# A change to a kernel

A Trainium2 kernel in raw Bass. Each change is traced through the code before it is run; then its result is given, and at the end why.

## The inputs

From the reference program:

~~~python
D_MODEL = 1024
BATCH = 1
SEQ = 512
DEPTH = 1
N_MEM = 256
EPS = 1e-6
GLA_HEADS = 4
GLA_DK = D_MODEL // (2 * GLA_HEADS)
GLA_DV = D_MODEL // GLA_HEADS
GLA_RANK = 16
GLA_GATE_NORM = 16.0
GLA_CHUNK = 64
DSA_HEADS = 8
DSA_KV_HEADS = 2
DSA_HD = D_MODEL // DSA_HEADS
IDX_HEADS = 8
IDX_DIM = 64
TOPK_MAX = 256
Q_BLOCK = 128
REL_BUCKETS = 32
REL_MAX_DIST = 128
X_HEADS = 4
X_HD = D_MODEL // X_HEADS
N_BRANCH = 3
SPLIT_SIZES = (
    GLA_HEADS * GLA_DK,
    GLA_HEADS * GLA_DK,
    GLA_HEADS * GLA_DV,
    GLA_RANK,
    GLA_HEADS * GLA_DV,
    DSA_HEADS * DSA_HD,
    DSA_KV_HEADS * DSA_HD,
    DSA_KV_HEADS * DSA_HD,
    IDX_HEADS * IDX_DIM,
    IDX_DIM,
    IDX_HEADS,
    DSA_HEADS * DSA_HD,
    X_HEADS * X_HD,
    X_HEADS * X_HD,
    N_BRANCH * D_MODEL,
)
W_IN_COLS = 11352
DEPTH_2 = 2
N_A_LAYERS = DEPTH_2 // 2
N_B_LAYERS = DEPTH_2 - N_A_LAYERS
HEAD_DIM = 64
ROPE_THETA = 10000.0
MLSTM_HEADS = 4
MLSTM_DQK = MLSTM_DV // 2
MLSTM_CHUNK = 64
def setup_inputs(seed=0):
    out = dict(first_inputs(seed))
    for name, value in second_inputs(seed + 1).items():
        if name != "x":
            out[name + "_2"] = value
    return out
def setup_inputs(seed=0):
    import zlib
    import numpy as np
    out = dict(_drawn_inputs(seed))
    spreads = {}
    factors = {'g_mem': 5.444,
     'g_mem_2': 3.64,
     'sinks_b_2': 27.334,
     'b_gla_a': 3.147,
     'g_gla': 2.872,
     'g_mlstm_out_2': 3.06,
     'g_kv_2': 8.0}
    for name, (base, spread) in spreads.items():
        noise = np.random.default_rng([zlib.crc32(name.encode()), seed]).standard_normal(out[name].shape)
        drawn = base * np.exp(spread * noise) if base else spread * noise
        out[name] = __import__('jax').numpy.asarray(drawn.astype(out[name].dtype))
    for name, factor in factors.items():
        out[name] = (out[name] * factor).astype(out[name].dtype)
    return out
~~~

## The kernel

This version passes the check below. Parts that the changes do not touch are left out, as marked.

~~~python
import math
from contextlib import ExitStack
import numpy as np
import concourse.bass as bass
from concourse import mybir
F32 = mybir.dt.float32
F32R = mybir.dt.float32r
I32 = mybir.dt.int32
U32 = mybir.dt.uint32
ALU = mybir.AluOpType
ACT = mybir.ActivationFunctionType
AX = mybir.AxisListType
P = 128
D = 1024
T = 512
NT = T // P
KT = D // P
C = 256
M = 256
# ... lines 20 to 26 left out
ML_H, ML_DK, ML_DV = 4, 96, 192
SOFTCAP = 15.0
SW_H, SW_KV, SW_HD = 12, 4, 64
MEM_H, MEM_HD = 4, 64
# ... lines 31 to 41 left out
V_PRE, V_MEM, V_GLA, V_MIX0, V_FFN0, V_KV, V_MIX1, V_FFN1, V_MEM0, V_MEM1 = (
# ... lines 43 to 57 left out
def slots():
    out = []
    def full(w, col, r0=0, rt=KT, n=C):
        out.append([(w, r0, rt, col, n, 0)])
    def run(w, col, n, **k):
        for c in range(0, n, C):
            full(w, col + c, **k)
# ... lines 65 to 84 left out
    for c in range(4):
        full("w_in", O_GATES + 2 * D + C * c)
        full("w_x_out", C * c)
# ... lines 88 to 98 stand in the diff
            for c in range(3):
                out.append([("w_in_b", 0, KT, 64 * SWA_ORDER[4 * c + i], 64, 64 * i) for i in range(4)])
            full("w_in_b", 768)
# ... lines 102 to 112 left out
class Waits:
    def __init__(self, eng, chain):
        self.eng, self.chain, self.at, self.links = eng, chain, {}, 0
    def next(self, sem, by=1):
        self.at[sem.name] = self.at.get(sem.name, 0) + by
        self.eng.wait_ge(sem, self.at[sem.name])
    def link(self, instruction):
        self.links += 1
        instruction.then_inc(self.chain, 1)
        self.eng.wait_ge(self.chain, self.links)
def build(nc, stream, x_in, mem_in, mem2_in, consts, cols, gposts, wup, gmlb, pos_in, line, out):
    ctx = ExitStack()
    with ctx:
# ... lines 126 to 129 left out
            def place(tensor, at, shape, dt=F32):
                with ExitStack() as inner:
                    if at:
                        inner.enter_context(nc.sbuf_tensor(f"before_{tensor}", [P, int(at * 256)], F32))
                    return inner.enter_context(nc.sbuf_tensor(tensor, shape, dt))
# ... lines 135 to 140 left out
        K = sb("K", [P, K_ALL])
        V = sb("V", [P, V_COLS])
        gpost = sb("gpost", [P, D])
        small = sb("small", [P, 512])
        place, close = region("H", 32)
# ... lines 146 to 152 stand in the diff
        close()
        place, close = region("XR", 16)
        X = place("X", 0, [P, NT, D])
# ... lines 156 to 159 left out
        place, close = region("R", 99)
        yhi = place("yhi", 0, [P, KT, T], F32R)
        ylo = place("ylo", 16, [P, KT, T], F32R)
        merged = place("merged", 32, [P, KT, T])
        dhi = place("dhi", 64, [P, KT, T], F32R)
        dlo = place("dlo", 80, [P, KT, T], F32R)
        diag = place("diag", 88, [P, NT, P])
        mdiag = place("mdiag", 90, [P, 2, P])
        junk1 = place("junk1", 0, [P, NT, C])
        junk2 = place("junk2", 92, [P, NT, C])
        o_mix = place("o_mix", 48, [P, NT, D])
        ztmp = place("ztmp", 48, [P, 2, T])
        gsig = place("gsig", 52, [P, 2, T])
# ... lines 173 to 199 left out
        mk = place("mk", 64, [P, 8, M])
        mv = place("mv", 72, [P, 2, D])
        xo = place("xo", 80, [P, 8, T])
# ... lines 203 to 210 stand in the diff
        mv2 = place("mv2", 79, [P, 2, M])
        lq = place("lq", 32, [P, ML_H, T])
        lk = place("lk", 40, [P, ML_H, T])
        lv = place("lv", 48, [P, NT, ML_H, ML_DV + 1])
        lo = place("lo", 61, [P, NT, 768])
        mq = place("mq", 73, [P, 2, T])
# ... lines 217 to 235 stand in the diff
        slg = place("slg", 89, [P, 2, NT, C])
        spt = place("spt", 81, [P, 7, P])
        cs = place("cs", 97, [P, 2, NT, 32])
# ... lines 239 to 243 left out
        PS = ctx.enter_context(nc.psum_tensor("PS", [P, 8, 512], F32))
        def col(tensor, a, n=1):
            return tensor[:, a:a + n]
        ident = K[:, K_ID:K_ID + P]
        u64 = K[:, K_U64:K_U64 + P]
        u128 = K[:, K_U128:K_U128 + P]
# ... lines 250 to 252 left out
        lcm = K[:, K_LCM:K_LCM + P]
# ... lines 254 to 256 left out
        epsc = K[:, K_EPS:K_EPS + 1]
        ss = small[:, 0:16]
        root = small[:, 16:32]
# ... lines 260 to 266 left out
        lgt = small[:, 136:168].rearrange("p (t g) -> p t g", t=NT)
        lex = small[:, 184:200].rearrange("p (t h) -> p t h", t=NT)
        lgf = small[:, 200:216].rearrange("p (t h) -> p t h", t=NT)
        bi = small[:, 216:280].rearrange("p (s j h) -> p s j h", s=4, j=4)
        rstd16 = small[:, 280:296]
# ... lines 272 to 274 left out
        posf = small[:, 312:316]
        posi = small[:, 316:320].bitcast(I32)
        lden = small[:, 320:324]
# ... lines 278 to 286 stand in the diff
            return S[name]
        raw_ready = [sem(f"raw_ready{p}") for p in range(2)]
# ... lines 289 to 291 left out
        pair_free = [sem(f"pair_free{p}") for p in range(2)]
# ... lines 293 to 309 left out
        def _(pe):
# ... lines 311 to 321 left out
            def gemm_features(hi, lo, groups=(0, P), tokens=T, arrival=None):
                nonlocal n, m
                slot_begin()
                p = n % 2
                for g, c in enumerate(groups):
                    for k in range(KT):
                        if arrival and g == 0:
                            arrival(k)
                        last = three(PS[:, 2 * (m % 2) + g, 0:tokens], k, KT,
                                     (whi[:, p, k, c:c + P], wlo[:, p, k, c:c + P]), (hi[:, k, :], lo[:, k, :]))
                last.then_inc(slot_used[p], 1)
                n, m = n + 1, m + 1
            def gemm_tokens(hi, lo, width=C, tiles=NT, arrival=None):
                nonlocal n, m
                slot_begin()
                p = n % 2
                for t in range(tiles):
                    out_ = PS[:, 2 * (m % 2) + t // 2, (t % 2) * C:(t % 2) * C + width]
                    for k in range(KT):
                        if arrival and t == 0:
                            arrival(k)
                        last = three(out_, k, KT, (hi[:, k, t * P:t * P + P], lo[:, k, t * P:t * P + P]),
                                     (whi[:, p, k, 0:width], wlo[:, p, k, 0:width]))
                last.then_inc(slot_used[p], 1)
                n, m = n + 1, m + 1
# ... lines 347 to 352 stand in the diff
                for t in range(tiles):
                    w.next(ready)
                    for k in range(KT):
                        last = nc.tensor.matmul(PS[:, k, t * P:t * P + P], src[:, t, k * P:k * P + P], diagonals[:, t, :],
                                                start=True, stop=True)
                        if t == tiles - 1:
                            last.then_inc(S["norm_turned"], 1)
                w.next(S["hlo_ready"], 4)
            def normed(k):
# ... lines 362 to 588 left out
                        n += 1
                w.next(S["ffo_free"], 2)
# ... lines 591 to 636 stand in the diff
                    w.next(S["y_lo"])
                for t in range(NT):
                    if k == 0:
                        w.next(S["hm_done"])
                    last = nc.tensor.transpose(PS[:, 4 + k % 4, t * P:t * P + P],
                                               hm[:, t].rearrange("p h d -> p (h d)")[:, k * P:k * P + P], ident)
# ... lines 643 to 672 stand in the diff
                for t in range(NT):
                    k0 = max(t - 1, 0) * P
# ... lines 675 to 699 left out
        def _(act):
            w = Waits(act, S["act_chain"])
            n = m = 0
            def copy(out_, in_, scale=1.0, func=ACT.Copy):
                return nc.scalar.activation(out_, in_, func, scale=scale)
# ... lines 705 to 710 left out
            def pair():
                return PS[:, 2 * (m % 2):2 * (m % 2) + 2, :]
            def pair_tokens():
                return pair().rearrange("p b (u c) -> p (b u) c", u=2)
            def taken(instruction):
                nonlocal n, m
                instruction.then_inc(pair_free[m % 2], 1)
                split(n + 2)
                n, m = n + 1, m + 1
            def computed():
                act.wait_ge(slot_used[n % 2], n // 2 + 1)
            def store_features(dst, c, scale=1.0, tokens=T):
                computed()
                taken(copy(dst[:, 2 * c:2 * c + 2, :], pair()[:, :, 0:tokens], scale))
            def store_tokens(dst, c, scale=1.0, tiles=NT, func=ACT.Copy):
                computed()
                taken(copy(dst[:, :, c * C:(c + 1) * C], pair_tokens()[:, 0:tiles, :], scale, func))
            def passed():
                nonlocal n, m
                split(n + 2)
                n, m = n + 1, m + 1
            def row_roots(src, junk, tiles, out_, arrival, signal):
                for t in range(tiles):
                    arrival(t)
                    w.link(nc.scalar.activation(junk[:, t], src[:, t], ACT.Square, accum_out=ss[:, out_ + t:out_ + t + 1]))
                    nc.scalar.activation(root[:, out_ + t:out_ + t + 1], ss[:, out_ + t:out_ + t + 1], ACT.Sqrt, bias=epsc,
                                         scale=1.0 / D).then_inc(S[signal], 1)
            def new_roots(o):
                row_roots(X, o, NT, 4, lambda t: w.next(S["x_new"]), "norm_root")
            def memory_roots(src, junk, loads):
                row_roots(src, junk, 2, 8, lambda t: act.wait_ge(S["mem_loaded"], 16 * loads), "mem_root")
            def upper(gain, hi, ks=range(KT)):
                for k in ks:
                    w.next(S["norm_turned"])
                    copy(hi[:, k, :], PS[:, k, 0:hi.shape[2]], V[:, gain + k:gain + k + 1]).then_inc(S["hhi_ready"], 1)
# ... lines 746 to 756 left out
            def mixed(junk):
                for c in range(4):
                    computed()
# ... lines 760 to 768 stand in the diff
            def z_products(o):
# ... lines 770 to 773 left out
            def output_upper(o, c):
                w.next(S["z_prod"])
                copy(yhi[:, 2 * c:2 * c + 2, :], o[:, 2 * c:2 * c + 2, :]).then_inc(S["y_hi"], 1)
            def merge(last=False):
                for c in range(4):
                    computed()
                    if c:
                        act.wait_ge(pair_free[(m + 1) % 2], (m + 1) // 2)
                    taken(copy(gsig[:, :, :], pair(), func=ACT.Sigmoid))
                    passed()
                    if last:
                        w.next(S["merged_ready"])
                        copy(dhi[:, 2 * c:2 * c + 2, :], merged[:, 2 * c:2 * c + 2, :]).then_inc(S["y_hi"], 1)
# ... lines 787 to 798 left out
            def memory_attention(heads, cross, dst):
                p_, pt_ = (xp, xpt) if cross else (xp2, xpt2)
                def exps(h):
                    for t in range(NT):
                        last = nc.scalar.activation(p_[:, h % 2, t, :],
                                                    PS[:, 2 * (h % 2) + t // 2, (t % 2) * C:(t % 2) * C + C], ACT.Exp,
                                                    bias=nmax[:, h % 2, t:t + 1], accum_out=psum_[:, h % 2, t:t + 1])
# ... lines 806 to 877 left out
            def exps(u):
                L = (u // 4 + 1) * P
                for i in range(2):
                    last = nc.scalar.activation(lg[:, u % 2, i, 0:L], lg[:, u % 2, i, 0:L], ACT.Exp,
                                                bias=nmax[:, u % 2, i:i + 1], accum_out=psum_[:, u % 2, i:i + 1])
# ... lines 883 to 886 left out
            def output(u):
                qt, heads = u // 4, 2 * (u % 4)
# ... lines 889 to 904 left out
            def feed_forward(gain):
# ... lines 906 to 912 left out
                with act.Fori(0, FFT // 2) as i:
                    act.wait_ge(slot_used[sg], i + (kg + 1))
                    copy(fs[:, :, :], PS[:, 2 * pg:2 * pg + 2, :], func=ACT.Silu).then_inc(pair_free[pg], 1)
# ... lines 916 to 931 left out
                o_roots()
# ... lines 933 to 982 stand in the diff
            for ks in (range(4), range(4, KT)):
                split_before = w.at[S["norm_turned"].name] + ks[0]
                upper(V_KV, hhi, ks)
                for i, k in enumerate(ks):
# ... lines 987 to 1006 stand in the diff
                                         accum_out=psum_[:, h % 2, t:t + 1])
                return nc.scalar.activation(esink[:, h % 2, :], nmax[:, h % 2, :], ACT.Exp, bias=V[:, V_SINK + h:V_SINK + h + 1])
# ... lines 1009 to 1019 left out
        def _(dve):
# ... lines 1021 to 1027 left out
            def pair():
                return PS[:, 2 * (m % 2):2 * (m % 2) + 2, :]
            def passed(count=1):
                nonlocal n, m
                for _ in range(count):
                    split(n + 2)
                    n, m = n + 1, m + 1
            def stored():
                for b in range(2):
                    dve.wait_ge(pair_free[b], (m + 1 - b) // 2)
# ... lines 1038 to 1041 left out
            def memory_diagonals():
                for t in range(2):
                    diagonal(t, mdiag, 8, S["mem_root"], S["mdiag_ready"])
            def lower(gain, hi, lo, ks=range(KT)):
                for k in ks:
                    w.next(S["hhi_ready"])
                    V_.scalar_tensor_tensor(lo[:, k, :], PS[:, k, 0:hi.shape[2]], V[:, gain + k:gain + k + 1],
                                            hi[:, k, :], ALU.mult, ALU.subtract).then_inc(S["hlo_ready"], 1)
            def take_output(o, c, banks, free):
                w.next(S["o_sq"])
                if c == 3:
                    V_.tensor_reduce(ss[:, 0:NT], part[:, :, :], AX.X, ALU.add).then_inc(S["o_sum"], 1)
                V_.tensor_tensor(o[:, :, c * C:(c + 1) * C], banks,
                                 gpost[:, c * C:(c + 1) * C].unsqueeze(1).broadcast_to([P, NT, C]), ALU.mult).then_inc(free, 1)
# ... lines 1056 to 1061 left out
            def residual(o, more=True):
                w.next(S["o_root"])
                w.link(V_.reciprocal(rstd[:, 0:NT], root[:, 0:NT]))
                for t in range(NT):
                    V_.scalar_tensor_tensor(X[:, t], o[:, t], rstd[:, t:t + 1], X[:, t], ALU.mult, ALU.add).then_inc(S["x_new"], 1)
                    if more and t:
# ... lines 1068 to 1078 stand in the diff
                    .then_inc(S["y_lo"], 1)
            def z_products(o):
                for c in range(4):
                    oc = o[:, 2 * c:2 * c + 2, :]
                    dve.wait_ge(pair_free[m % 2], m // 2 + 1)
                    V_.tensor_tensor(oc, oc, ztmp[:, :, :], ALU.mult).then_inc(S["z_prod"], 1)
                    passed()
                    output_lower(o, c)
            def merge(branch):
                nonlocal n, m
                for c in range(4):
                    mc = merged[:, 2 * c:2 * c + 2, :]
                    dve.wait_ge(pair_free[m % 2], m // 2 + 1)
                    passed()
                    dve.wait_ge(slot_used[n % 2], n // 2 + 1)
                    if branch == 0:
                        last = V_.tensor_tensor(mc, pair(), gsig[:, :, :], ALU.mult)
                        last.then_inc(pair_free[m % 2], 1)
# ... lines 1097 to 1111 left out
            def attention(units, p, count, peaks, sink=False):
                def scale(u):
# ... lines 1114 to 1257 left out
            def feed_forward(gain, loads, more=True):
# ... lines 1259 to 1264 left out
                with dve.Fori(0, FFT // 2) as i:
# ... lines 1266 to 1276 left out
                    V_.tensor_tensor(wlo[:, su], raw[:, su], whi[:, su], ALU.subtract).then_inc(lo_ready[su], 1)
# ... lines 1278 to 1288 left out
            dve.wait_ge(S["x_again"], 16)
            residual(o_mix)
# ... lines 1291 to 1299 stand in the diff
            w.next(S["gate_abs"])
# ... lines 1301 to 1350 stand in the diff
            for ks in (range(4), range(4, KT)):
# ... lines 1352 to 1362 stand in the diff
                                    inv.unsqueeze(1).broadcast_to([P, NT, 32]), ALU.mult))
            for j in range(2):
# ... lines 1365 to 1368 left out
                w.link(V_.scalar_tensor_tensor(arg, kf, -TURN[2], arg, ALU.mult, ALU.add))
                if j == 0:
# ... lines 1371 to 1395 stand in the diff
                V_.tensor_tensor(slg[:, b, 0, P:C], ps_[:, 0, P:C], swa[:, P:C], ALU.add)
                w.link(V_.tensor_tensor(slg[:, b, 1:NT], ps_[:, 1:NT, :], swa.unsqueeze(1).broadcast_to([P, NT - 1, C]), ALU.add))
# ... lines 1398 to 1407 left out
        def _(pool):
            w = Waits(pool, S["pool_chain"])
            def gain(i):
                if i:
                    pool.wait_ge(S["x_new"], NT * i)
                pool.dma_start(gpost[:, :], gposts[i:i + 1, :].broadcast_to([P, D])).then_inc(S["gpost_loaded"], 16)
            gain(0)
            w.next(S["line_ready"])
            pool.dma_start(bass.AP(line.tensor, 0, [[LINE_HEAD, DSA_H], [LINE + 1, P], [1, 384]]),
                           linet[:, :].unsqueeze(1).broadcast_to([DSA_H, P, 384])).then_inc(S["line_stored"], 16)
# ... lines 1418 to 1427 left out
            pool.dma_start(memx[:, :, :], mem_in.rearrange("(t p) d -> p t d", p=P)).then_inc(S["mem_loaded"], 16)
            gain(1)
            pool.dma_start(memxa[:, :, :], mem2_in.rearrange("(t p) d -> p t d", p=P)).then_inc(S["mem_loaded"], 16)
            pool.dma_start(gmb[:, :], gmlb.broadcast_to([P, 768])).then_inc(S["gml_loaded"], 16)
            gain(2)
            gain(3)
            pool.dma_start(memx[:, :, :], mem2_in.rearrange("(t p) d -> p t d", p=P)).then_inc(S["mem_loaded"], 16)
            gain(4)
        @block.sync
        def _(sp):
            for t in range(NT):
                sp.dma_start(X[:, t, :], x_in[t * P:t * P + P, :]).then_inc(S[f"x_loaded{t}"], 16)
# ... lines 1440 to 1489 left out
        for name, row, tiles, column, width, place in pieces:
# ... lines 1491 to 1493 left out
    for at, v in ((V_PRE, a["g_pre"][0]), (V_MEM, a["g_mem"][0]), (V_GLA, a["g_gla"][0]),
                  (V_MIX0, a["g_mix_pre_2"][0]), (V_FFN0, a["g_ffn_pre_2"][0]), (V_KV, a["g_kv_2"]),
                  (V_MIX1, a["g_mix_pre_2"][1]), (V_FFN1, a["g_ffn_pre_2"][1]),
                  (V_MEM0, a["g_mem_2"][0]), (V_MEM1, a["g_mem_2"][1])):
# ... lines 1498 to 1521 left out
~~~

## The check

Each version is built for the chip and then run in the instruction-level simulator with its race detector on. The run must end, and the outputs must be finite and agree with the reference within bounds. A version can fail by a data race, a semaphore race, a deadlock, NaN or inf, wrong values, a read of memory that it has not written, or a refusal by the build. The simulator fills memory that was never written with NaN and refuses most reads of bytes that still belong to an earlier tile.

## Change 1, to the kernel above

~~~diff
--- before.py
+++ after.py
@@ -88,11 +88,12 @@
     run("w_o", 0, 1024)
     for layer in range(2):
         if layer == 0:
-            for c in range(8):
+            full("w_in_a", 2304, n=8)
+            for c in range(4):
                 full("w_in_a", 192 * c, n=192)
-            run("w_in_a", 1536, 768)
-            full("w_in_a", 2304, n=8)
-            full("w_in_a", 2312)
+            for h in range(ML_H):
+                full("w_in_a", 192 * (4 + h), n=192)
+                full("w_in_a", 1536 + C * h if h < 3 else 2312)
         else:
             full("w_kv", 0)
             full("w_kv", 256)
@@ -146,7 +147,6 @@
         hhi = place("hhi", 0, [P, KT, T], F32R)
         hlo = place("hlo", 16, [P, KT, T], F32R)
         o_ffn = place("o_ffn", 0, [P, NT, D])
-        hm = place("hm", 0, [P, NT, ML_H, ML_DV])
         xp2 = place("xp2", 16, [P, 2, NT, M])
         xpt2 = place("xpt2", 24, [P, 2, T])
         mo = place("mo", 28, [P, 2, T])
@@ -203,8 +203,8 @@
         memx = place("memx", 64, [P, 2, D])
         memxa = place("memxa", 0, [P, 2, D])
         memj = place("memj", 72, [P, 2, D])
-        mhi = place("mhi", 8, [P, KT, M], F32R)
-        mlo = place("mlo", 16, [P, KT, M], F32R)
+        mhi = place("mhi", 0, [P, KT, M], F32R)
+        mlo = place("mlo", 8, [P, KT, M], F32R)
         xp = place("xp", 0, [P, 2, NT, M])
         xpt = place("xpt", 8, [P, 2, T])
         mk2 = place("mk2", 77, [P, 2, M])
@@ -217,19 +217,22 @@
         gT = place("gT", 81, [P, T])
         lw = place("lw", 81, [P, T])
         Lb = place("Lb", 83, [P, ML_H, T])
-        at = place("at", 8, [P, 2, NT, T])
+        at = place("at", 8, [P, NT, T])
+        hm = place("hm", 16, [P, NT, ML_H, ML_DV])
+        yahi = place("yahi", 32, [P, KT, T], F32R)
+        yalo = place("yalo", 0, [P, KT, T], F32R)
         ljunk = place("ljunk", 94, [P, ML_DV])
         gmb = place("gmb", 91, [P, 768])
         bhi = place("bhi", 0, [P, KT, T], F32R)
         blo = place("blo", 16, [P, KT, T], F32R)
         sk = place("sk", 32, [P, NT, C])
         sv = place("sv", 36, [P, NT, C])
-        sq = place("sq", 40, [P, NT, 768])
+        sq = place("sq", 40, [P, 3, NT, C])
         qrT = place("qrT", 40, [P, 6, T])
         mqb = place("mqb", 52, [P, 2, T])
-        ra = place("ra", 56, [P, 768])
-        rb = place("rb", 59, [P, 768])
-        sqr = place("sqr", 62, [P, NT, 768])
+        ra = place("ra", 56, [P, NT, C])
+        rb = place("rb", 92, [P, NT, C])
+        sqr = place("sqr", 62, [P, 3, NT, C])
         so = place("so", 62, [P, 6, T])
         skr = place("skr", 81, [P, NT, C])
         krT = place("krT", 85, [P, 2, T])
@@ -278,9 +281,9 @@
         blast = small[:, 324:332]
         def seen(qt):
             return maskt[:, sum(MASK_COLS[:qt - 1]):sum(MASK_COLS[:qt])]
-        def score_bank(h, s):
-            bank, at_ = ((0, 0), (1, 0), (2, 0), (1, 384))[s]
-            return PS[:, 3 * (h % 2) + bank, at_:at_ + T - s * P]
+        def score_bank(s):
+            bank, at_ = ((4, 0), (5, 0), (6, 0), (5, 384))[s]
+            return PS[:, bank, at_:at_ + T - s * P]
         S = {}
         def sem(name):
             S[name] = ctx.enter_context(nc.semaphore(name))
@@ -347,6 +350,8 @@
             def stored():
                 for b in range(2):
                     pe.wait_ge(pair_free[b], (m + 1 - b) // 2)
+            def all_but_last_stored():
+                pe.wait_ge(pair_free[m % 2], m // 2)
             def turn_normed(src, diagonals, ready):
                 stored()
                 tiles = diagonals.shape[1]
@@ -591,46 +596,46 @@
             def memory_parts(q_):
                 return lambda h: [(q_, mk2, (slice(MEM_HD * (h % 2), MEM_HD * (h % 2) + MEM_HD), h // 2))]
             turn_normed(X, diag, S["diag_ready"])
-            for c in range(4):
-                gemm_features(hhi, hlo, groups=(0, ML_DK), arrival=None if c else normed)
-            for c in range(4):
-                gemm_tokens(hhi, hlo, width=ML_DV)
-            for c in range(3):
-                gemm_tokens(hhi, hlo)
-            gemm_features(hhi, hlo, groups=(0,))
-            gemm_features(hhi, hlo)
-            turn_normed(memxa, mdiag, S["mdiag_ready"])
-            gemm_features(mhi, mlo, tokens=M, arrival=normed)
-            gemm_tokens(mhi, mlo, tiles=2)
-            stored()
-            for t in range(NT):
-                last = nc.tensor.transpose(PS[:, 4, t * 8:t * 8 + 8], gT[0:8, t * P:t * P + P], ident[0:8, 0:8])
-            last.then_inc(S["gt_turned"], 1)
-            w.next(S["logf_ready"])
-            nc.tensor.matmul(PS[:, 4, 0:16], u128, small[:, 200:216], start=True, stop=True).then_inc(S["cl_psum"], 1)
+            gemm_features(hhi, hlo, groups=(0,), arrival=normed)
+            for c in range(4):
+                gemm_features(hhi, hlo, groups=(0, ML_DK))
+                if c == 1:
+                    for t in range(NT):
+                        last = nc.tensor.transpose(PS[:, 4, t * 8:t * 8 + 8], gT[0:8, t * P:t * P + P], ident[0:8, 0:8])
+                    last.then_inc(S["gt_turned"], 1)
+                elif c == 2:
+                    w.next(S["logf_ready"])
+                    nc.tensor.matmul(PS[:, 4, 0:16], u128, small[:, 200:216], start=True, stop=True).then_inc(S["cl_psum"], 1)
             w.next(S["bi_ready"])
             for h in range(ML_H):
                 for t in range(NT):
                     last = nc.tensor.matmul(PS[:, 4 + h, t * P:t * P + P], lgf[:, t, h:h + 1].broadcast_to([P, P]), u128,
                                             start=True, stop=True)
             last.then_inc(S["lb_psum"], 1)
-            w.next(S["lb_ready"])
-            for h in range(-1, ML_H):
-                if h + 1 < ML_H:
-                    for s in range(NT):
-                        last = nc.tensor.matmul(score_bank(h + 1, s), lk[0:ML_DK, h + 1, s * P:s * P + P], lq[0:ML_DK, h + 1, s * P:T],
-                                                start=True, stop=True)
-                    last.then_inc(S["lsc_psum"], 1)
-                if h >= 0:
-                    w.next(S["at_ready"])
-                    if h:
-                        w.next(S["hm_ready"])
-                    for t in range(NT):
-                        for s in range(t + 1):
-                            last = nc.tensor.matmul(PS[:, 6 + t // 2, (t % 2) * C:(t % 2) * C + ML_DV + 1],
-                                                    at[:, h % 2, s, t * P:t * P + P], lv[:, s, h, :], start=(s == 0), stop=(s == t))
-                    last.then_inc(S["num_psum"], 1)
+            for h in range(ML_H):
+                gemm_tokens(hhi, hlo, width=ML_DV)
+                w.next(S["hm_ready"] if h else S["lb_ready"])
+                all_but_last_stored()
+                for s in range(NT):
+                    last = nc.tensor.matmul(score_bank(s), lk[0:ML_DK, h, s * P:s * P + P], lq[0:ML_DK, h, s * P:T],
+                                            start=True, stop=True)
+                last.then_inc(S["lsc_psum"], 1)
+                if h < 3:
+                    gemm_tokens(hhi, hlo)
+                else:
+                    gemm_features(hhi, hlo)
+                all_but_last_stored()
+                w.next(S["at_ready"])
+                for t in range(NT):
+                    for s in range(t + 1):
+                        last = nc.tensor.matmul(PS[:, 6 + t // 2, (t % 2) * C:(t % 2) * C + ML_DV + 1],
+                                                at[:, s, t * P:t * P + P], lv[:, s, h, :], start=(s == 0), stop=(s == t))
+                last.then_inc(S["num_psum"], 1)
             w.next(S["hm_ready"])
+            turn_normed(memxa, mdiag, S["mdiag_ready"])
+            gemm_features(mhi, mlo, tokens=M, arrival=normed)
+            gemm_tokens(mhi, mlo, tiles=2)
+            stored()
             memory_attention(MEM_H, memory_parts(mq), mv2, False)
             for k in range(6):
                 if k >= 4:
@@ -643,30 +648,35 @@
                 last.then_inc(S["hm_turned"], 1)
             w.next(S["y_lo"], 5)
             for c in range(4):
-                gemm_tokens(yhi, ylo)
+                gemm_tokens(yahi, yalo)
             feed_forward()
             turn_normed(X, diag, S["diag_ready"])
             w.next(S["hlo_ready"], 4)
             gemm_tokens(hhi, hlo, arrival=normed)
             gemm_tokens(hhi, hlo)
+            def turn_rotated(i):
+                w.next(S["rope_done"])
+                for j in range(2):
+                    b = 2 * i + j
+                    if b >= 4:
+                        w.next(S["rot_copied"])
+                    for t in range(NT):
+                        src = (sqr[:, i - 1] if i else skr)[:, t, j * P:j * P + P]
+                        last = nc.tensor.transpose(PS[:, 4 + b % 4, t * P:t * P + P], src, ident)
+                    last.then_inc(S["rope_turned"], 1)
+            turn_rotated(0)
             w.next(S["hlo_ready"], 4)
-            for c in range(3):
+            gemm_tokens(bhi, blo)
+            for c in range(1, 3):
                 gemm_tokens(bhi, blo)
+                turn_rotated(c)
             gemm_features(bhi, blo)
+            turn_rotated(3)
+            w.next(S["rot_copied"], 4)
             turn_normed(memx, mdiag, S["mdiag_ready"])
             gemm_features(mhi, mlo, tokens=M, arrival=normed)
             gemm_tokens(mhi, mlo, tiles=2)
             stored()
-            for b in range(8):
-                if b >= 4:
-                    w.next(S["rot_copied"])
-                for t in range(NT):
-                    if b == 0:
-                        w.next(S["rope_done"])
-                    src = skr[:, t, b * P:b * P + P] if b < 2 else sqr[:, t, (b - 2) * P:(b - 1) * P]
-                    last = nc.tensor.transpose(PS[:, 4 + b % 4, t * P:t * P + P], src, ident)
-                last.then_inc(S["rope_turned"], 1)
-            w.next(S["rot_copied"], 4)
             def logits(h, bank):
                 place_, kv = SWA_ORDER.index(h), h // 3
                 r = slice(SW_HD * (kv % 2), SW_HD * (kv % 2) + SW_HD)
@@ -760,9 +770,9 @@
                     o_squares(c, pair_tokens(), junk)
                     passed()
                 o_roots()
-            def split_output(src, count, at=0):
+            def split_output(src, count, at=0, hi=yhi):
                 for c in range(count):
-                    copy(yhi[:, at + 2 * c:at + 2 * c + 2, :], src[:, 2 * c:2 * c + 2, :]).then_inc(S["y_hi"], 1)
+                    copy(hi[:, at + 2 * c:at + 2 * c + 2, :], src[:, 2 * c:2 * c + 2, :]).then_inc(S["y_hi"], 1)
             def z_gate(c):
                 computed()
                 taken(copy(zbuf[:, 2 * c:2 * c + 2, :], pair(), func=ACT.Silu))
@@ -933,50 +943,48 @@
             new_roots(o_mix)
             upper(V_MIX0, hhi)
             memory_roots(memxa, memj, 2)
+            computed()
+            taken(copy(gT[0:8, :], pair()[0:8, 0, :]))
             for c in range(4):
                 computed()
                 dst = (lq if c < 2 else lk)[0:ML_DK, 2 * (c % 2):2 * (c % 2) + 2, :]
                 taken(copy(dst, pair()[0:ML_DK], 1.0 if c < 2 else ML_DK ** -0.5))
+                if c == 1:
+                    w.next(S["gate_soft"])
+                    copy(lgt[:, :, :], lgt[:, :, :], 1.0 / SOFTCAP, ACT.Tanh).then_inc(S["gate_abs"], 1)
+                    w.next(S["gate_exp"])
+                    w.link(copy(lex[:, :, :], lgt[:, :, 4:8], func=ACT.Abs))
+                    w.link(copy(lex[:, :, :], lex[:, :, :], -1.0, ACT.Exp))
+                    nc.scalar.activation(lex[:, :, :], lex[:, :, :], ACT.Ln, bias=1.0).then_inc(S["la_exp"], 1)
+            w.next(S["lb_psum"])
+            copy(Lb[:, :, :], PS[:, 4:8, :]).then_inc(S["lb_ready"], 1)
             for h in range(ML_H):
                 computed()
                 taken(copy(lv[:, :, h, 0:ML_DV], pair_tokens()[:, :, 0:ML_DV]))
-            for c in range(3):
-                store_tokens(lo, c, func=ACT.Sigmoid)
-            computed()
-            taken(copy(gT[0:8, :], pair()[0:8, 0, :]))
-            store_features(mq, 0, MEM_HD ** -0.5)
+                w.next(S["lw_arg"])
+                for s in range(NT):
+                    for j in range(s, NT):
+                        js = slice(j * P, j * P + P)
+                        src, bias = (at[:, s, js], 0.0) if j == s else (Lb[:, h, js], bi[:, s, j, h:h + 1])
+                        last = nc.scalar.activation(at[:, s, js], src, ACT.Exp, bias=bias)
+                last.then_inc(S["lw_exp"], 1)
+                if h < 3:
+                    store_tokens(lo, h, func=ACT.Sigmoid)
+                else:
+                    store_features(mq, 0, MEM_HD ** -0.5)
+                w.next(S["hm_ready"])
+                for t in range(NT):
+                    w.link(nc.scalar.activation(ljunk[:, :], hm[:, t, h, :], ACT.Square,
+                                                accum_out=ss[:, 4 * t + h:4 * t + h + 1]))
+            nc.scalar.activation(root[:, 0:16], ss[:, 0:16], ACT.Sqrt, bias=epsc, scale=1.0 / ML_DV).then_inc(S["hm_root"], 1)
             upper(V_MEM0, mhi)
             store_features(mk2, 0, tokens=M)
             store_tokens(mv2, 0, tiles=2)
-            w.next(S["gate_soft"])
-            copy(lgt[:, :, :], lgt[:, :, :], 1.0 / SOFTCAP, ACT.Tanh).then_inc(S["gate_abs"], 1)
-            w.next(S["gate_exp"])
-            w.link(copy(lex[:, :, :], lgt[:, :, 4:8], func=ACT.Abs))
-            w.link(copy(lex[:, :, :], lex[:, :, :], -1.0, ACT.Exp))
-            nc.scalar.activation(lex[:, :, :], lex[:, :, :], ACT.Ln, bias=1.0).then_inc(S["la_exp"], 1)
-            w.next(S["lb_psum"])
-            copy(Lb[:, :, :], PS[:, 4:8, :]).then_inc(S["lb_ready"], 1)
-            for h in range(-1, ML_H):
-                if h + 1 < ML_H:
-                    w.next(S["lw_arg"])
-                    b_ = (h + 1) % 2
-                    for s in range(NT):
-                        for j in range(s, NT):
-                            js = slice(j * P, j * P + P)
-                            src, bias = (at[:, b_, s, js], 0.0) if j == s else (Lb[:, h + 1, js], bi[:, s, j, h + 1:h + 2])
-                            last = nc.scalar.activation(at[:, b_, s, js], src, ACT.Exp, bias=bias)
-                    last.then_inc(S["lw_exp"], 1)
-                if h >= 0:
-                    w.next(S["hm_ready"])
-                    for t in range(NT):
-                        w.link(nc.scalar.activation(ljunk[:, :], hm[:, t, h, :], ACT.Square,
-                                                    accum_out=ss[:, 4 * t + h:4 * t + h + 1]))
-            nc.scalar.activation(root[:, 0:16], ss[:, 0:16], ACT.Sqrt, bias=epsc, scale=1.0 / ML_DV).then_inc(S["hm_root"], 1)
             memory_attention(MEM_H, False, mo)
             for k in range(6):
                 w.next(S["hm_turned"])
-                copy(yhi[:, k, :], PS[:, 4 + k % 4, :]).then_inc(S["y_hi"], 1)
-            split_output(mo, 1, at=6)
+                copy(yahi[:, k, :], PS[:, 4 + k % 4, :]).then_inc(S["y_hi"], 1)
+            split_output(mo, 1, at=6, hi=yahi)
             mixed(junk2)
             feed_forward(V_FFN0)
             new_roots(o_ffn)
@@ -987,20 +995,26 @@
                     act.wait_ge(S["hlo_ready"], split_before + i + 1)
                     copy(bhi[:, k, :], PS[:, k, :], V[:, V_MIX1 + k:V_MIX1 + k + 1]).then_inc(S["hhi_ready"], 1)
             memory_roots(memx, memj, 3)
+            for j in range(2):
+                w.next(S["rope_arg"])
+                copy(cs[:, j], cs[:, j], func=ACT.Sin).then_inc(S["rope_sin"], 1)
+            def store_rotated(i):
+                for j in range(2):
+                    w.next(S["rope_turned"])
+                    b = 2 * i + j
+                    copy(qrT[:, b - 2, :] if i else krT[:, b, :], PS[:, 4 + b % 4, :]).then_inc(S["rot_copied"], 1)
             store_tokens(sk, 0)
             store_tokens(sv, 0)
-            for c in range(3):
-                store_tokens(sq, c, SW_HD ** -0.5)
+            store_rotated(0)
+            store_tokens(sq[:, 0], 0, SW_HD ** -0.5)
+            for c in range(1, 3):
+                store_tokens(sq[:, c], 0, SW_HD ** -0.5)
+                store_rotated(c)
             store_features(mqb, 0, MEM_HD ** -0.5)
+            store_rotated(3)
             upper(V_MEM1, mhi)
             store_features(mk2, 0, tokens=M)
             store_tokens(mv2, 0, tiles=2)
-            for j in range(2):
-                w.next(S["rope_arg"])
-                copy(cs[:, j], cs[:, j], func=ACT.Sin).then_inc(S["rope_sin"], 1)
-            for b in range(8):
-                w.next(S["rope_turned"])
-                copy(krT[:, b, :] if b < 2 else qrT[:, b - 2, :], PS[:, 4 + b % 4, :]).then_inc(S["rot_copied"], 1)
             def exps(h):
                 for t in range(NT):
                     nc.scalar.activation(slg[:, h % 2, t, :], slg[:, h % 2, t, :], ACT.Exp, bias=nmax[:, h % 2, t:t + 1],
@@ -1068,11 +1082,11 @@
                         diagonal(t - 1, diag, 4, S["norm_root"], S["diag_ready"])
                 if more:
                     diagonal(NT - 1, diag, 4, S["norm_root"], S["diag_ready"])
-            def split_output(src, count, at_=0):
+            def split_output(src, count, at_=0, hi=yhi, lo_=ylo):
                 for c in range(count):
                     w.next(S["y_hi"])
-                    V_.tensor_tensor(ylo[:, at_ + 2 * c:at_ + 2 * c + 2, :], src[:, 2 * c:2 * c + 2, :],
-                                     yhi[:, at_ + 2 * c:at_ + 2 * c + 2, :], ALU.subtract).then_inc(S["y_lo"], 1)
+                    V_.tensor_tensor(lo_[:, at_ + 2 * c:at_ + 2 * c + 2, :], src[:, 2 * c:2 * c + 2, :],
+                                     hi[:, at_ + 2 * c:at_ + 2 * c + 2, :], ALU.subtract).then_inc(S["y_lo"], 1)
             def output_lower(o, c):
                 w.next(S["y_hi"])
                 V_.tensor_tensor(ylo[:, 2 * c:2 * c + 2, :], o[:, 2 * c:2 * c + 2, :], yhi[:, 2 * c:2 * c + 2, :], ALU.subtract)\
@@ -1291,9 +1305,7 @@
             lower(V_MIX0, hhi, hlo)
             memory_diagonals()
             V_.memset(lv[:, :, :, ML_DV:ML_DV + 1], 1.0).then_inc(S["ones_ready"], 1)
-            passed(13)
-            lower(V_MEM0, mhi, mlo)
-            passed(2)
+            passed(3)
             w.next(S["gt_turned"])
             V_.tensor_tensor(lgt, PS[:, 4, 0:32].rearrange("p (t g) -> p t g", t=NT),
                              V[:, V_BG:V_BG + 8].unsqueeze(1).broadcast_to([P, NT, 8]), ALU.add).then_inc(S["gate_soft"], 1)
@@ -1301,50 +1313,56 @@
             V_.tensor_scalar(lgt, lgt, SOFTCAP, None, ALU.mult).then_inc(S["gate_exp"], 1)
             w.next(S["la_exp"])
             V_.scalar_tensor_tensor(lgf, lgt[:, :, 4:8], 0.0, lex, ALU.min, ALU.subtract).then_inc(S["logf_ready"], 1)
+            passed()
             w.next(S["cl_psum"])
             for t in range(NT):
                 last = V_.tensor_tensor(bi[:, t, t, :], lgt[:, t, 0:4], PS[:, 4, 4 * t:4 * t + 4], ALU.subtract)
             last.then_inc(S["bi_ready"], 1)
             w.next(S["bi_ready"])
+            passed()
             w.next(S["lb_ready"])
             for s in range(NT):
                 for j in range(s + 1, NT):
                     w.link(V_.tensor_tensor(bi[:, s, j, :], bi[:, s, j - 1, :], Lb[:, :, j * P - 1], ALU.add))
-            for h in range(-1, ML_H):
-                if h + 1 < ML_H:
-                    aw = at[:, (h + 1) % 2]
-                    for s in range(NT):
-                        ssl = slice(s * P, s * P + P)
-                        last = V_.scalar_tensor_tensor(aw[:, s, ssl], Lb[:, h + 1, ssl], bi[:, s, s, h + 1:h + 2], lcm, ALU.add, ALU.add)
-                    last.then_inc(S["lw_arg"], 1)
-                if h >= 0:
-                    w.next(S["num_psum"])
-                    num = PS[:, 6:8, :].rearrange("p b (u c) -> p (b u) c", u=2)
-                    w.link(V_.tensor_copy(lden.unsqueeze(2), num[:, :, ML_DV:ML_DV + 1]))
-                    w.link(V_.scalar_tensor_tensor(lden, lden, -1.0, lden, ALU.mult, ALU.max))
-                    w.link(V_.tensor_scalar(lden, lden, 1.0, None, ALU.max))
-                    w.link(V_.reciprocal(lden, lden))
-                    V_.tensor_tensor(hm[:, :, h, :], num[:, :, 0:ML_DV], lden.unsqueeze(2).broadcast_to([P, NT, ML_DV]), ALU.mult)\
-                        .then_inc(S["hm_ready"], 1)
-                if h + 1 < ML_H:
-                    w.next(S["lw_exp"])
-                    w.next(S["lsc_psum"])
-                    for s in range(NT):
-                        last = V_.tensor_tensor(aw[:, s, s * P:T], aw[:, s, s * P:T], score_bank(h + 1, s), ALU.mult)
-                    last.then_inc(S["at_ready"], 1)
+            for h in range(ML_H):
+                for s in range(NT):
+                    ssl = slice(s * P, s * P + P)
+                    last = V_.scalar_tensor_tensor(at[:, s, ssl], Lb[:, h, ssl], bi[:, s, s, h:h + 1], lcm, ALU.add, ALU.add)
+                last.then_inc(S["lw_arg"], 1)
+                passed()
+                w.next(S["lw_exp"])
+                w.next(S["lsc_psum"])
+                for s in range(NT):
+                    last = V_.tensor_tensor(at[:, s, s * P:T], at[:, s, s * P:T], score_bank(s), ALU.mult)
+                last.then_inc(S["at_ready"], 1)
+                if h == 3:
+                    dve.wait_ge(S["gml_loaded"], 16)
+                    stored()
+                    for t in range(NT):
+                        w.link(V_.tensor_tensor(lo[:, t, :], lo[:, t, :], gmb[:, :], ALU.mult))
+                passed()
+                w.next(S["num_psum"])
+                num = PS[:, 6:8, :].rearrange("p b (u c) -> p (b u) c", u=2)
+                w.link(V_.tensor_copy(lden.unsqueeze(2), num[:, :, ML_DV:ML_DV + 1]))
+                w.link(V_.scalar_tensor_tensor(lden, lden, -1.0, lden, ALU.mult, ALU.max))
+                w.link(V_.tensor_scalar(lden, lden, 1.0, None, ALU.max))
+                w.link(V_.reciprocal(lden, lden))
+                V_.tensor_tensor(hm[:, :, h, :], num[:, :, 0:ML_DV], lden.unsqueeze(2).broadcast_to([P, NT, ML_DV]), ALU.mult)\
+                    .then_inc(S["hm_ready"], 1)
+            lower(V_MEM0, mhi, mlo)
             w.next(S["hm_root"])
             w.link(V_.reciprocal(rstd16, root[:, 0:16]))
-            dve.wait_ge(S["gml_loaded"], 16)
             for t in range(NT):
-                hr = hm[:, t].rearrange("p h d -> p (h d)")
-                w.link(V_.tensor_tensor(hm[:, t], hm[:, t], rstd16[:, 4 * t:4 * t + 4].unsqueeze(2).broadcast_to([P, 4, ML_DV]), ALU.mult))
-                w.link(V_.tensor_tensor(hr, hr, gmb[:, :], ALU.mult))
-                V_.tensor_tensor(hr, hr, lo[:, t, :], ALU.mult).then_inc(S["hm_done"], 1)
+                for h in range(ML_H):
+                    last = V_.scalar_tensor_tensor(hm[:, t, h, :], hm[:, t, h, :], rstd16[:, 4 * t + h:4 * t + h + 1],
+                                                   lo[:, t, h * ML_DV:(h + 1) * ML_DV], ALU.mult, ALU.mult)
+                last.then_inc(S["hm_done"], 1)
+            passed(2)
             memory_attention(MEM_H, False)
             for k in range(6):
                 w.next(S["y_hi"])
-                V_.tensor_tensor(ylo[:, k, :], PS[:, 4 + k % 4, :], yhi[:, k, :], ALU.subtract).then_inc(S["y_lo"], 1)
-            split_output(mo, 1, at_=6)
+                V_.tensor_tensor(yalo[:, k, :], PS[:, 4 + k % 4, :], yahi[:, k, :], ALU.subtract).then_inc(S["y_lo"], 1)
+            split_output(mo, 1, at_=6, hi=yahi, lo_=yalo)
             mixed(2)
             residual(o_mix)
             feed_forward(V_FFN0, 3)
@@ -1352,11 +1370,8 @@
                 lower(V_KV, hhi, hlo, ks)
                 lower(V_MIX1, bhi, blo, ks)
             memory_diagonals()
-            passed(6)
-            lower(V_MEM1, mhi, mlo)
-            passed(2)
-            ang, arg = ra[:, 0:128].rearrange("p (t d) -> p t d", t=NT), ra[:, 128:256].rearrange("p (t d) -> p t d", t=NT)
-            ki, kf = rb[:, 0:128].bitcast(I32).rearrange("p (t d) -> p t d", t=NT), ra[:, 256:384].rearrange("p (t d) -> p t d", t=NT)
+            ang, arg, ki, kf = (b_[:, 0, i:i + 128].rearrange("p (t d) -> p t d", t=NT)
+                                for b_, i in ((ra, 0), (ra, 128), (rb.bitcast(I32), 0), (rb, 128)))
             dve.wait_ge(S["pos_loaded"], 16)
             w.link(V_.tensor_copy(posf, posi))
             w.link(V_.tensor_tensor(ang, posf.unsqueeze(2).broadcast_to([P, NT, 32]),
@@ -1371,25 +1386,28 @@
                     w.link(V_.tensor_scalar(arg, arg, math.pi / 2, None, ALU.add))
                 V_.tensor_scalar(cs[:, j], arg, PI_IN, -PI_IN, ALU.min, ALU.max).then_inc(S["rope_arg"], 1)
                 w.next(S["rope_sin"])
-            stored()
-            for t in range(NT):
-                for heads, src, dst in ((SW_KV, sk, skr), (SW_H, sq, sqr)):
-                    x = src[:, t].rearrange("p (h a d) -> p h a d", a=2, d=32)
-                    y = dst[:, t].rearrange("p (h a d) -> p h a d", a=2, d=32)
-                    width = heads * SW_HD
-                    xc = ra[:, 0:width].rearrange("p (h a d) -> p h a d", a=2, d=32)
-                    xs = rb[:, 0:width].rearrange("p (h a d) -> p h a d", a=2, d=32)
-                    sin = cs[:, 1, t, :].unsqueeze(1).broadcast_to([P, heads, 32])
-                    V_.tensor_tensor(ra[:, 0:width].rearrange("p (h d) -> p h d", d=32), src[:, t].rearrange("p (h d) -> p h d", d=32),
-                                     cs[:, 0, t, :].unsqueeze(1).broadcast_to([P, 2 * heads, 32]), ALU.mult)
-                    V_.tensor_tensor(xs[:, :, 0, :], x[:, :, 1, :], sin, ALU.mult)
-                    w.link(V_.tensor_tensor(xs[:, :, 1, :], x[:, :, 0, :], sin, ALU.mult))
-                    V_.tensor_tensor(y[:, :, 0, :], xc[:, :, 0, :], xs[:, :, 0, :], ALU.subtract)
-                    last = V_.tensor_tensor(y[:, :, 1, :], xc[:, :, 1, :], xs[:, :, 1, :], ALU.add)
-                    if heads == SW_KV:
-                        w.link(last)
-                last.then_inc(S["rope_done"], 1)
+            def rotate(src, dst):
+                stored()
+                w4 = "p t (h a d) -> p t h a d"
+                x, y, xc, xs = (b_.rearrange(w4, a=2, d=32) for b_ in (src, dst, ra, rb))
+                cos = cs[:, 0].unsqueeze(2).broadcast_to([P, NT, 8, 32])
+                sin = cs[:, 1].unsqueeze(2).broadcast_to([P, NT, 4, 32])
+                V_.tensor_tensor(ra[:, :, :].rearrange("p t (h d) -> p t h d", d=32), src.rearrange("p t (h d) -> p t h d", d=32),
+                                 cos, ALU.mult)
+                V_.tensor_tensor(xs[:, :, :, 0, :], x[:, :, :, 1, :], sin, ALU.mult)
+                w.link(V_.tensor_tensor(xs[:, :, :, 1, :], x[:, :, :, 0, :], sin, ALU.mult))
+                V_.tensor_tensor(y[:, :, :, 0, :], xc[:, :, :, 0, :], xs[:, :, :, 0, :], ALU.subtract)
+                V_.tensor_tensor(y[:, :, :, 1, :], xc[:, :, :, 1, :], xs[:, :, :, 1, :], ALU.add).then_inc(S["rope_done"], 1)
                 w.next(S["rope_done"])
+            passed()
+            rotate(sk[:, :, :], skr[:, :, :])
+            passed()
+            for c in range(3):
+                passed()
+                rotate(sq[:, c], sqr[:, c])
+            passed()
+            lower(V_MEM1, mhi, mlo)
+            passed(2)
             def peaks(h):
                 b, ps_ = h % 2, PS[:, 2 * (h % 2):2 * (h % 2) + 2, :].rearrange("p b (u c) -> p (b u) c", u=2)
                 V_.memset(slg[:, b, 0, 0:P], NEG)
~~~

### Trace

**1. Hunks in order.**
- `slots()`: layer 0 takes the `n=8` gate slot first, then four 192-wide slots, then four pairs.
- `hm` moves from region H to R at 16. `mhi`/`mlo` move to 0 and 8. `at` becomes single-buffered. `yahi`/`yalo` are new at 32 and 0. `sq`, `ra`, `rb` and `sqr` are reshaped, with `rb` at 92.
- `score_bank` uses banks 4, 5 and 6 for every head.
- PE: adds `all_but_last_stored`; gates early; heads interleaved with gemms; `turn_normed(memxa, mdiag, ...)` after the heads. Layer 1 turns the rotated tiles early and `memx` after them.
- ACT and DVE: the same reordering. `split_output` takes its destination, the gain folds into `lo`, and `rotate` is new.

**2. Slot order.** Old: 8+3+1+1 = 13 slots. New: 1+4+8 = 13. PE runs `groups=(0,)` once, four feature gemms, then `gemm_tokens(width=ML_DV)` followed by `gemm_tokens` (h<3) or `gemm_features` (h=3, column 2312). ACT takes gT, four q/k, then lv and lo (or mq) per head. DVE counts `passed(3)`, 1, 1, then two per head: 13. The three streams agree.

**3. Can the gate chain deadlock?** PE after c=1 signals `gt_turned`. DVE has passed three slots (gT, c=0, c=1) and sends `gate_soft`. ACT, after taking c=1, answers `gate_abs` and `la_exp`, and DVE sends `logf_ready`. PE waits for it only after the c=2 gemm, whose splits were made two slots ahead. DVE then passes c=2, takes `cl_psum` and gives `bi_ready`; PE waits for it only after issuing c=3. Whether gT is stored before the transpose at c=1 rests on `slot_begin`, which is left out. Nothing printed closes a cycle.

**4. Head loop.** h=0: PE waits `lb_ready`, writes scores to banks 4 to 6, increments `lsc_psum`, runs the lo gemm in banks 0 to 3, waits `at_ready`, and writes numerators in 6 and 7. Could bank 6 collide? DVE has read the scores before `at_ready`, and the next scores wait `hm_ready`. h=1 and h=2 repeat this. h=3 runs the mq gemm. PE takes `hm_ready` at h=1, 2, 3 and once after, four against four increments. Is `lv[:, :, h]` stored in time? `pe.wait_ge(pair_free[m % 2], m // 2)` after the second gemm covers the pair two back, the lv one. At h=3 `stored()` on DVE covers lo of h=2 before the `gmb` product. This part holds.

**5. Bytes in R, layer 0, in KiB.** memxa 0–8, at 8–16, hm 16–28, lq 32–40, lk 40–48, lv 48–60.1, lo 61–73, mq 73–77, mk2 77–79, mv2 79–81, gT 81–83, Lb 83–91 (4·512·4 = 8 KiB), gmb 91–94. From the upper list: diag 88–90 (4·128·4 = 2 KiB) and mdiag 90–91 (2·128·4 = 1 KiB). Does anything read mdiag after Lb is written?

**6. Following mdiag.** `memory_diagonals()` writes it before `ones_ready`. ACT runs `copy(Lb[:, :, :], PS[:, 4:8, :])` after `lb_psum`, before the head loop. `Lb[:, 3, 256:512]` is byte 83·1024 + 6144 + 1024 = 90 KiB up to 91 KiB: exactly mdiag. Formerly PE's `turn_normed(memxa, mdiag, ...)` came before the `lb_psum` matmuls. Now it follows the last `w.next(S["hm_ready"])`, and no printed line writes mdiag again in between. The moving operand `diagonals[:, t, :]` is therefore cumulative log forget gates of head 3, identical on every partition, not a diagonal of reciprocal roots.

**7. Is that a race rather than wrong data?** DVE's mdiag writes precede its `bi_ready` in a chain of waits; PE waits `bi_ready` before `lb_psum`; ACT waits `lb_psum`. The PE read is after `lb_ready`. All three accesses are ordered, so it is a clean read of the wrong bytes. They are finite, so `mhi`/`mlo`, `mk2` and `mv2` are finite and wrong. The exponentials of memory attention take the bias `nmax`, so NaN is not expected.

**8. mhi over memxa.** `mhi[:, k]` lies at k to k+1 KiB, and memxa tile 1 columns of step k' at 4+k'/2 KiB. `norm_turned` for k comes on the last tile, so tile 0 is entirely read. For k=6 the bytes 6–7 hold k'=4 and 5, both done; k=7 holds 6 and 7, both done. The Trainium skill says in "TensorE: Matmul & The Clock Gate" that matmuls complete in program order, so one increment covers the earlier ones. Closed.

**9. Other layer 0 aliases.** mlo 8–16 over at: PE's last read of `at` is before `turn_normed`, and `stored()` precedes it too. yahi over lq/lk and yalo over mhi/mlo come after memory attention. xp2 16–24 and mo 28–32 in H lie over hlo, whose last gemm (mq) is finished. The first model's mhi at 0–8 may meet buffers in lines left out; this stays open.

**10. Layer 1 waits.** `hlo_ready` gets 16: PE takes 4 in `turn_normed`, 4, presumably 4 in `normed`, and 4 after `turn_rotated(0)`. Could banks 4 and 5 be overwritten while `lower(V_MIX1)` reads them? `turn_rotated` first waits `rope_done`, which DVE sends after both lowers; ACT's bhi copies precede those lowers through `hhi_ready`. `rot_copied`: waits at b=4 to 7 plus 4 make 8, against 8 copies. DVE passes 1+1+3+1 = 6 slots. Good.

**11. Layer 1 bytes.** sq and qrT share 40–52: `store_rotated(1)` writes qrT 0 and 1 at 40–44, where `sq[:, 0]` has been rotated. krT 85–89 over diag: X was turned already. rb 92–96 avoids mdiag and cs. sqr is 62–74 (3·4·256·4 = 12 KiB), memx is 64–72, and no region call stands between their declarations. `rotate(sq[:, 0], sqr[:, 0])` writes 62–66, c=1 writes 66–70, and c=2 writes 70–74. PE's `turn_normed(memx, mdiag, ...)` now follows `turn_rotated(3)`, so it turns rotated queries in place of memory. Formerly the rotation followed `lower(V_MEM1, ...)`. ACT's root reads of memx precede the `sk` store that `stored()` waits for, so this too is ordered.

**12. Operands.** `rotate` uses patterns of partition plus four dims before the half index is fixed to one value, and the cos product has three free dims. Each has at most three free dims. The folded `scalar_tensor_tensor` has a `[P, 1]` scalar and two R tensors, all starting at partition 0. No refusal is seen.

**13. Weighing.** Two overwrites are certain on every schedule: Lb over mdiag in layer 0, first, and sqr over memx in layer 1. Each is ordered by semaphores and each feeds finite but foreign data into the memory keys and values of the second model. No cycle or unordered pair turned up in the printed lines. The forecast is a run that ends with finite outputs away from the reference.

Verdict before the run: it gives wrong values (chance of passing: 4 in 100).

### Result

The version read memory that it had not written, or went out of bounds.

~~~text
RuntimeError: Attempt to read data for sbuf tensor mdiag (id: 43) accessed memory that's potentially conflicting with
  - Lb (line 135, 
~~~

## Trying a fix

Step 6 found this: the message, cut after Lb's first line number, names the refused read of `mdiag`, 90 to 91 KiB, under Lb's 83 to 91. A repair needs diagonals outside Lb. Step 11's twin, `sqr` over unread `memx`, needs separate bytes too.

~~~diff
--- before.py
+++ after.py
@@ -148,4 +148,5 @@
         hlo = place("hlo", 16, [P, KT, T], F32R)
         o_ffn = place("o_ffn", 0, [P, NT, D])
+        sqr = place("sqr", 0, [P, 3, NT, C])
         xp2 = place("xp2", 16, [P, 2, NT, M])
         xpt2 = place("xpt2", 24, [P, 2, T])
@@ -220,4 +221,5 @@
         at = place("at", 8, [P, NT, T])
         hm = place("hm", 16, [P, NT, ML_H, ML_DV])
+        mdiaga = place("mdiaga", 28, [P, 2, P])
         yahi = place("yahi", 32, [P, KT, T], F32R)
         yalo = place("yalo", 0, [P, KT, T], F32R)
@@ -233,5 +235,4 @@
         ra = place("ra", 56, [P, NT, C])
         rb = place("rb", 92, [P, NT, C])
-        sqr = place("sqr", 62, [P, 3, NT, C])
         so = place("so", 62, [P, 6, T])
         skr = place("skr", 81, [P, NT, C])
@@ -633,5 +634,5 @@
                 last.then_inc(S["num_psum"], 1)
             w.next(S["hm_ready"])
-            turn_normed(memxa, mdiag, S["mdiag_ready"])
+            turn_normed(memxa, mdiaga, S["mdiag_ready"])
             gemm_features(mhi, mlo, tokens=M, arrival=normed)
             gemm_tokens(mhi, mlo, tiles=2)
@@ -1054,7 +1055,7 @@
                 w.link(V_.reciprocal(rstd[:, at_ + t:at_ + t + 1], root[:, at_ + t:at_ + t + 1]))
                 V_.tensor_scalar(out_[:, t, :], ident, rstd[:, at_ + t:at_ + t + 1], None, ALU.mult).then_inc(signal, 1)
-            def memory_diagonals():
+            def memory_diagonals(to=mdiag):
                 for t in range(2):
-                    diagonal(t, mdiag, 8, S["mem_root"], S["mdiag_ready"])
+                    diagonal(t, to, 8, S["mem_root"], S["mdiag_ready"])
             def lower(gain, hi, lo, ks=range(KT)):
                 for k in ks:
@@ -1304,5 +1305,5 @@
             residual(o_mix)
             lower(V_MIX0, hhi, hlo)
-            memory_diagonals()
+            memory_diagonals(mdiaga)
             V_.memset(lv[:, :, :, ML_DV:ML_DV + 1], 1.0).then_inc(S["ones_ready"], 1)
             passed(3)
~~~

`mdiaga` takes 28 to 29 KiB of R, just past `hm`, and no printed layer 0 buffer touches it before its read. `sqr` takes 0 to 12 KiB of H; `stored()` puts its first write after the `hhi` gemms, and `xp2` starts at 16. Semaphore counts and region totals stay unchanged. Risk remains in left-out buffers and in the reordered layer 1, which the first run never reached. Chance of passing: 77 in 100.

The patched version passed the check.

The run confirms that the two moves together satisfy the check; it does not prove either alone, and the patched version was not run on a chip. The patch cures the overwrite: layer 0's memory diagonals and the rotated queries move to bytes that no printed line overwrites before they are read, and `sqr` no longer lies over `memx`, with no wait added and the change's order kept. It gives up 1 KiB of R at 28. The printed code shows no further place to mend.

## Why change 1 failed

The rule that decides is the checker's rule on bytes that two tensors share: most reads through one tensor of bytes last written through another are refused, this matmul's read of `mdiag` among them, whatever the semaphores order. Before the change, PE turned memxa before it issued the matmuls that the Lb copy waits for, so the shared bytes did no harm. By the code a chip would be harmed too: PE would multiply memxa by cumulative gates (not run).

The trace in hindsight. Steps 5 and 6 found the pair with the right bytes. The error is in step 7, "a clean read of the wrong bytes", carried into step 13's forecast of finite wrong outputs. It assumed that semaphore order leaves only a numerical difference, while the check's own text says that the simulator refuses such a read, so the run stops before any output is compared.

Step 11's second overwrite, `sqr` over `memx`, follows from the printed code, but the failing run stopped in layer 0 and never reached it. The patched version does not have it: `sqr` lies at 0 to 12 KiB of region H, whose `hhi` is no longer needed by then.

To carry over. When a change moves a tensor's reader later, list every tensor placed over its bytes that is written after the moved tensor's own last write and before the new read. If one is, on bytes that the read covers, semaphore order does not save the read, and this checker refuses most such reads instead of reporting wrong values.
